# A change to a kernel

A Trainium2 kernel in raw Bass. Each change is traced through the code before it is run; then its result is given, and at the end why.

## The inputs

From the reference program:

~~~python
D_MODEL = 2048
BATCH = 1
SEQ = 256
DEPTH = 1
CHUNK = 64
EPS = 1e-6
ATTN_WIDTH = D_MODEL // 2
HEAD_DIM = 64
N_Q_HEADS = ATTN_WIDTH // HEAD_DIM
N_KV_HEADS = max(1, N_Q_HEADS // 8)
Q_PER_KV = N_Q_HEADS // N_KV_HEADS
WINDOW = 128
WINDOW_CHUNKS = max(1, WINDOW // CHUNK)
KEY_BLOCK = WINDOW_CHUNKS * CHUNK
RET_WIDTH = D_MODEL - ATTN_WIDTH
RET_HEAD_DIM = 256
N_RET_HEADS = RET_WIDTH // RET_HEAD_DIM
D_FF = 4 * D_MODEL
KV_WIDTH = N_KV_HEADS * HEAD_DIM
IN_COLS = ATTN_WIDTH + 2 * KV_WIDTH + 4 * RET_WIDTH
N_MOD = 6
kernel_name = "hybrid_swa_sink_retention_block"
_drawn_inputs = setup_inputs
def setup_inputs(seed: int = 0) -> dict:
    key = jax.random.key(seed)
    ks = jax.random.split(key, 16)
    f32 = jnp.float32
    nrm = lambda k, shape, s: jax.random.normal(k, shape, f32) * s
    return {
        "x": nrm(ks[0], (BATCH, SEQ, D_MODEL), 1.0),
        "c": nrm(ks[1], (BATCH, D_MODEL), 1.0),
        "w_ada": nrm(ks[2], (DEPTH, D_MODEL, N_MOD * D_MODEL), 0.5 * D_MODEL ** -0.5),
        "b_ada": nrm(ks[3], (DEPTH, N_MOD * D_MODEL), 0.01),
        "g_mix": 1.0 + nrm(ks[4], (DEPTH, D_MODEL), 0.02),
        "w_in": nrm(ks[5], (DEPTH, D_MODEL, IN_COLS), D_MODEL ** -0.5),
        "beta_attn": 1.0 + nrm(ks[6], (DEPTH, ATTN_WIDTH), 0.02),
        "sinks": nrm(ks[7], (DEPTH, N_Q_HEADS), 1.0),
        "g_ret": 1.0 + nrm(ks[8], (DEPTH, RET_WIDTH), 0.02),
        "w_out": nrm(ks[9], (DEPTH, D_MODEL, D_MODEL), D_MODEL ** -0.5),
        "g_ffn": 1.0 + nrm(ks[10], (DEPTH, D_MODEL), 0.02),
        "w1": nrm(ks[11], (DEPTH, D_MODEL, D_FF), D_MODEL ** -0.5),
        "w2": nrm(ks[12], (DEPTH, D_FF, D_MODEL), D_FF ** -0.5),
        "g_final": 1.0 + nrm(ks[13], (D_MODEL,), 0.02),
    }
def setup_inputs(seed=0):
    import zlib
    import numpy as np
    out = dict(_drawn_inputs(seed))
    spreads = {}
    factors = {'b_ada': 2.878,
     'g_mix': 5.408,
     'beta_attn': 25.723,
     'sinks': 8.0,
     'g_ret': 38.336,
     'g_ffn': 18.901,
     'g_final': 7.88}
    for name, (base, spread) in spreads.items():
        noise = np.random.default_rng([zlib.crc32(name.encode()), seed]).standard_normal(out[name].shape)
        drawn = base * np.exp(spread * noise) if base else spread * noise
        out[name] = __import__('jax').numpy.asarray(drawn.astype(out[name].dtype))
    for name, factor in factors.items():
        out[name] = (out[name] * factor).astype(out[name].dtype)
    return out
~~~

## The kernel

This version passes the check below. Parts that the changes do not touch are left out, as marked.

~~~python
from contextlib import ExitStack
import numpy as np
import concourse.bass as bass
from concourse import mybir
F32 = mybir.dt.float32
F32R = mybir.dt.float32r
ACT = mybir.ActivationFunctionType
ALU = mybir.AluOpType
AX_X = mybir.AxisListType.X
P = 128
D = 2048
T = 256
TT = T // P
KT = D // P
CHUNK = 64
HEAD = 64
# ... lines 17 to 21 left out
FF = 4 * D
EPS = 1e-6
G = 2048
STAGES = 4
SLOTS = 6
FEAT_COLS = 256
TOK_COLS = 512
STRIPS = D // TOK_COLS
# ... lines 30 to 49 left out
J_OR = J_OA + STRIPS
J_MLP = J_OR + STRIPS
# ... lines 52 to 57 left out
SUPER = FF // D
G_MLP = len(GROUPS)
F_JOBS = D // FEAT_COLS
T_GROUPS = 4
SH1, SC1, GT1, SH2, SC2, GT2 = (n * D for n in range(6))
MOD_UNITS = [(GT1, 1), (SC2, 0), (GT2, 1)]
ACC_OF = (None, 0, 1, 1, 0)
PRE = 5 * KT
# ... lines 66 to 82 left out
ITEM_OF_TILE = [i for i, item in enumerate(ITEMS) if item[0] == "tile"]
# ... lines 84 to 86 left out
V_MIX, V_FFN, V_BETA, V_GRET, V_C = 0, 16, 32, 40, 48
def key_count(t):
    return P * (t + 1)
def build(nc, x, c, w_ada, b_ada, g_mix, w_in, beta_attn, sinks, g_ret, w_out, g_ffn, w1, w2,
          g_final, consts, decay_in, out):
    with ExitStack() as ctx:
# ... lines 93 to 102 left out
        x_sb = sb("x_sb", [P, TT, D], F32, region(16))
        act_hl = sb("act_hl", [P, KT, 2 * T], F32R, region(32))
# ... lines 105 to 112 left out
        h2_T = sb("h2_T", [P, KT, T], F32, y_at)
        hid_hl = sb("hid_hl", [P, KT, 2 * T], F32R, y_at)
        stage_at = region(48)
        stage = sb("stage", [P, SLOTS, G], F32, stage_at)
        gate_rows = sb("gate_rows", [P, 2, D], F32, stage_at + STAGES * G * 4)
        w_hi = sb("w_hi", [P, 2, G], F32R, region(16))
        w_lo = sb("w_lo", [P, 2, G], F32R, region(16))
        acc = sb("acc", [P, 2, D], F32, region(16))
        r_at = region(16)
        q_T = sb("q_T", [P, PAIRS, T], F32, r_at)
        v_ret = sb("v_ret", [P, 2, TT, TOK_COLS], F32, r_at + 8192)
        f_acc = sb("f_acc", [P, TT, D], F32, r_at)
# ... lines 125 to 132 left out
        tmp = sb("tmp", [P, 2, T], F32, tmp_at)
# ... lines 134 to 137 left out
        small = sb("small", [P, 348], F32, region(348 / 256))
        assert place["at"] <= 229368
        vec_T = small[:, 0:64]
        scale1, shift1, scale2, shift2 = (small[:, 64 + 16 * n:80 + 16 * n] for n in range(4))
# ... lines 142 to 144 left out
        sq_sum = small[:, 208:216]
        rstd = small[:, 216:218]
        mean_sq = small[:, 218:220]
        mx = small[:, 220:224]
        nmax = small[:, 224:228]
        p_sum = small[:, 228:232]
        p_sink = small[:, 232:236]
        p_den = small[:, 236:240]
        p_inv = small[:, 240:244]
        bn6 = small[:, 244:292]
        bn2 = small[:, 292:308]
        gn_rstd = small[:, 308:316]
        d_sink = small[:, 316:320]
# ... lines 158 to 163 stand in the diff
        decay_loaded, gfin_loaded, out_stored = map(sem, ("decay_loaded", "gfin_loaded", "out_stored"))
        bias_loaded = [sem(f"bias_loaded{n}") for n in range(2)]
        stage_full = [sem(f"stage_full{n}") for n in range(SLOTS)]
        gate_rows_full = [sem(f"gate_rows_full{n}") for n in range(2)]
        hi_ready = sem("hi_ready")
        lo_ready = sem("lo_ready")
        group_used = sem("group_used")
        evacuated = sem("evacuated")
        cross_copied = sem("cross_copied")
        acc_zeroed, gate_rows_used, ones_set, inv_ready = map(
            sem, ("acc_zeroed", "gate_rows_used", "ones_set", "inv_ready"))
        vec_turned, vec_ready, mod_summed, mod_ready = map(sem, ("vec_turned", "vec_ready", "mod_summed", "mod_ready"))
        squares, normed, turned, turned_out = map(sem, ("squares", "normed", "turned", "turned_out"))
        h_ready, mod_hi, act_ready = map(sem, ("h_ready", "mod_hi", "act_ready"))
# ... lines 178 to 184 left out
        gate_spread, gate_copied, x_updated, hid_f32, hid_hi, hid_ready, act_out = map(
            sem, ("gate_spread", "gate_copied", "x_updated", "hid_f32", "hid_hi", "hid_ready", "act_out"))
        vec_step = sem("vec_step")
        out_ready = sem("out_ready")
        f_zeroed = sem("f_zeroed")
        var_ready, std_ready = map(sem, ("var_ready", "std_ready"))
        x_normed = sem("x_normed")
        rows_loaded, rows_summed = map(sem, ("rows_loaded", "rows_summed"))
        first_rows_done = sem("first_rows_done")
        tile_summed, tile_added, early_loaded, early_added, quarters_summed, quarters_copied = map(
            sem, ("tile_summed", "tile_added", "early_loaded", "early_added", "quarters_summed", "quarters_copied"))
        gained = sem("gained")
# ... lines 197 to 202 left out
        out_v = out[0].rearrange("(t p) n -> p t n", p=P)
# ... lines 204 to 227 left out
        def psum_of(j):
# ... lines 229 to 233 left out
            return ps_job[:, b[0], :].rearrange("p (k n) -> p k n", k=2) if len(b) == 1 else ps_job[:, b[0]:b[1] + 1, :]
        def result_of(j):
# ... lines 236 to 240 left out
            if kind == "wide":
                return qk_ret[:, (c0 - QR0) // P:(c0 - QR0) // P + 4, :]
            if c0 < GR0:
                return v_ret[:, (c0 - VR0) // TOK_COLS, :, :]
            return gate[:, :, c0 - GR0:c0 - GR0 + TOK_COLS]
        def pair_at(g, step):
# ... lines 247 to 252 stand in the diff
                if not isinstance(read, int) or read > 0:
                    sp.wait_ge(lo_ready, read)
                dst = stage[:, slot, 0:src.shape[1] * src.shape[2]].rearrange("p (k n) -> p k n", k=src.shape[1])
                sp.dma_start(dst, src).then_inc(stage_full[slot], 16)
            sources = [group_source(j, q) for j, q in GROUPS]
            for i, (what, n) in enumerate(ITEMS):
# ... lines 259 to 261 left out
                elif what == "tile" or what == "row":
                    k, c0 = n % KT, MOD_UNITS[n // KT - 3][0] if what == "tile" else SH2
                    src = w_ada[0, k * P:(k + 1) * P, c0:c0 + D].rearrange("p (a n) -> p a n", a=1)
                else:
                    src = sources[n]
                if SLOTS <= i < KT + SLOTS:
                    sp.wait_ge((tile_summed, tile_added)[i % 2], (i - SLOTS) // 2 + 1)
                load_group(src, i % SLOTS, READY[i - SLOTS] if i >= KT + SLOTS else 0)
                if (what, n) == ("group", G_OA + 3):
                    sp.wait_ge(pv_done, PAIRS)
                    sp.dma_start(decay[:, :, :], decay_in.rearrange("h p n -> p h n")).then_inc(decay_loaded, 16)
# ... lines 273 to 280 left out
            def w2_block(s, g0, with_ada):
                def job(n, n_static):
                    if with_ada:
                        sp.wait_ge(gate_rows_used, s * 4 + (3 + n_static))
                        rows = w_ada_v[:, bass.ds(s * 4 + (4 + n_static), 1), GT2:GT2 + D].rearrange("p a n -> p (a n)")
                        sp.dma_start(gate_rows[:, n_static % 2, :], rows).then_inc(gate_rows_full[n_static % 2], 16)
# ... lines 287 to 296 left out
            def load_gate_rows(m):
                if m >= 2:
                    sp.wait_ge(gate_rows_used, m - 1)
                else:
                    sp.wait_ge(lo_ready, READY[-1])
                sp.dma_start(gate_rows[:, m % 2, :], w_ada[0, m * P:(m + 1) * P, GT2:GT2 + D]).then_inc(gate_rows_full[m % 2], 16)
# ... lines 303 to 306 left out
            load_gate_rows(2)
            load_gate_rows(3)
            w1_block(0, G_MLP, 2)
            with sp.Fori(0, SUPER - 1) as s:
                w2_block(s, G_MLP + 16 + s * 32, True)
# ... lines 312 to 324 stand in the diff
            zeroed, biased = 0, [0, 0]
            def load_bias(dst, col, a):
                pool.dma_start(dst, b_ada[0:1, col:col + dst.shape[1]]).then_inc(bias_loaded[a], 16)
                biased[a] += 1
            def zero(a):
                nonlocal zeroed
                nc.gpsimd.memset(acc[:, a, :], 0.0).then_inc(acc_zeroed, 1)
                zeroed += 1
                pool.wait_ge(acc_zeroed, zeroed)
            for n in range(STRIPS):
# ... lines 335 to 342 left out
            def start_sum(u):
                col, a = MOD_UNITS[u]
                if col == GT2:
                    pool.wait_ge(gate_spread, STRIPS)
# ... lines 347 to 357 left out
            pool.wait_ge(mod_ready, 5)
            pool.dma_start(acc[:, 0, :], g_final.rearrange("(a n) -> a n", a=1).to_broadcast([P, D])).then_inc(gfin_loaded, 16)
            pool.wait_ge(squares, 2 + 2 * STRIPS)
            pool.wait_ge(act_ready, len(CHUNKS) + KT // 2)
            nc.gpsimd.memset(f_acc[:, :, :], 0.0).then_inc(f_zeroed, 1)
        @block.scalar
        def _(act):
# ... lines 365 to 376 left out
            def root(dst, src, n):
                act.wait_ge(var_ready, n)
                nc.scalar.activation(dst, src, ACT.Sqrt).then_inc(std_ready, 1)
            root(std, mean_sq, 1)
            def copy_normed(rounds):
                for r in rounds:
                    act.wait_ge(turned, r + 1)
                    nc.scalar.activation(xn_T[:, 2 * r:2 * r + 2, :], ps[:, r % 4, :].rearrange("p (k n) -> p k n", k=2),
                                         ACT.Copy).then_inc(turned_out, 1)
            copy_normed(range(4))
            def round_group(g, slot, ring, i_fill, width=G):
                act.wait_ge(stage_full[slot], 16 * i_fill)
                if not isinstance(g, int) or g >= 2:
                    act.wait_ge(group_used, g - 1)
                nc.scalar.activation(w_hi[:, ring, 0:width], stage[:, slot, 0:width], ACT.Copy).then_inc(hi_ready, 1)
# ... lines 392 to 397 left out
            def modulate(k0, n):
                for k in range(k0, k0 + n):
                    nc.scalar.activation(xn_T[:, k, :], xn_T[:, k, :], ACT.Identity,
                                         bias=shift1[:, k:k + 1], scale=scale1[:, k:k + 1]).then_inc(h_ready, 1)
            def modulated_head(k0, n):
                act.wait_ge(h_ready, k0 + n)
                nc.scalar.activation(act_hl[:, k0:k0 + n, 0:T], xn_T[:, k0:k0 + n, :], ACT.Copy).then_inc(mod_hi, 1)
            static_group(0)
            act.wait_ge(squares, 2)
            def modulate_segment(seg):
                act.wait_ge(mod_ready, seg + 1)
# ... lines 409 to 413 left out
            static_group(1)
            copy_normed(range(4, 8))
            def copy_gate(n, spread):
                act.wait_ge(gate_spread, spread)
                if spread > 1:
# ... lines 419 to 431 stand in the diff
            def keep_half(j):
                act.wait_ge(group_used, LAST_GROUP[j] + 1)
                if JOBS[j][1] == GR0:
                    act.wait_ge(act_ready, CHUNKS_BEFORE[2])
                nc.scalar.activation(result_of(j), psum_of(j), ACT.Copy).then_inc(evacuated, 1)
            def keep_attn_part(j):
                c0 = JOBS[j][1]
                act.wait_ge(group_used, LAST_GROUP[j] + 1)
                act.wait_ge(evacuated, j)
                act.wait_ge(qk_done, RET_HEADS)
                nc.scalar.activation(y_part[:, :, c0:c0 + TOK_COLS], psum_of(j), ACT.Copy).then_inc(evacuated, 1)
            def exps(b):
                act.wait_ge(logits_ready, b + 1)
                for t in range(TT):
                    nk, at = key_count(t), 256 * t
                    for e in range(2):
                        s = slice(at + e * nk, at + (e + 1) * nk)
                        i = 2 * t + e
                        nc.scalar.activation(probs[b % 2][:, s], probs[b % 2][:, s], ACT.Exp, bias=nmax[:, i:i + 1], accum_out=p_sum[:, i:i + 1]).then_inc(exp_done, 1)
# ... lines 451 to 459 left out
            def copy_probs_T(b):
# ... lines 461 to 463 left out
                nc.scalar.activation(probs_T[:, 256:768], ps[:, 2, :], ACT.Copy).then_inc(probs_T_ready, 1)
                nc.scalar.activation(probs_T[:, 0:256], ps[:, 3, 0:256], ACT.Copy).then_inc(probs_T_ready, 1)
            def attention_head(b):
                act.wait_ge(pv_done, b + 1)
                if b == 0:
                    act.wait_ge(group_used, G_B)
                nc.scalar.activation(act_hl[:, b, 0:T], ps[:, 3, 256:512], ACT.Copy, scale=vec_T[:, V_BETA + b:V_BETA + b + 1]).then_inc(att_hi, 1)
            def retention_head(h):
# ... lines 472 to 474 left out
                for e in range(2):
                    k = 2 * h + e
                    nc.scalar.activation(act_hl[:, PAIRS + k, 0:T], ps[:, h, e * T:(e + 1) * T], ACT.Copy,
                                         scale=vec_T[:, V_GRET + k:V_GRET + k + 1]).then_inc(ret_hi, 1)
            for g, (j, q) in enumerate(GROUPS):
# ... lines 480 to 487 left out
                if g - 2 == LAST_GROUP[J_V]:
                    act.wait_ge(evacuated, J_V)
                    act.wait_ge(group_used, LAST_GROUP[J_V] + 1)
                    nc.scalar.activation(result_of(J_V), psum_of(J_V), ACT.Copy).then_inc(evacuated, 1)
# ... lines 492 to 495 left out
                if g == G_B + 3:
                    act.wait_ge(kv_spread, 2)
                    nc.scalar.activation(k_dup[:, :, :], ps[:, 0, :].rearrange("p (k n) -> p k n", k=2), ACT.Copy,
                                         scale=float(HEAD) ** -0.5).then_inc(scaled_keys, 1)
# ... lines 500 to 505 left out
                if g in (LAST_GROUP[J_BGR] + 3, LAST_GROUP[J_BGR + 1] + 3):
                    n = (g - LAST_GROUP[J_BGR] - 3) // 2
                    act.wait_ge(evacuated, J_BGR + n + 1)
                    cols = slice(n * TOK_COLS, (n + 1) * TOK_COLS)
                    nc.scalar.activation(gate[:, :, cols], gate[:, :, cols], ACT.Silu).then_inc(gate_silu, 1)
                if g == G_OA + 4:
                    root(gn_std, gn_var, 2)
                if g in (G_OA + 6, G_OA + 7):
                    retention_head(2 * (g - G_OA - 6))
                    retention_head(2 * (g - G_OA - 6) + 1)
                if j > J_OR and q == 1:
                    row_squares(j - 1 - J_OR, v_ret[:, 0, 0, :])
# ... lines 518 to 530 stand in the diff
                return FILLS[u % STAGES] + (g0 - G_MLP + u) // STAGES + 1
            def hidden_cross(n, used, pair):
                if isinstance(n, int) and n == 0:
                    act.wait_ge(x_updated, TT * STRIPS)
                else:
                    act.wait_ge(hid_ready, n)
                copy_cross(used, pair)
            def hidden_head(n, k0):
                act.wait_ge(hid_f32, n + 1)
                nc.scalar.activation(hid_hl[:, bass.ds(k0, 2), 0:T], tmp[:, :, :], ACT.Copy).then_inc(hid_hi, 1)
            PB = J_MLP % 2
            def w1_first(n0, g0, fill0, after_w2):
# ... lines 543 to 549 left out
            def w1_two(n0, g0, fill0, m):
                for u in range(4):
                    jj, q = u // 2, u % 2
                    round_group(g0 + 4 + u + m * 4, u % STAGES, q, fill0(u) + 1 + m)
                    if q == 0:
                        hidden_cross(n0 + 1 + jj + m * 2, g0 + 4 + 2 * jj + m * 4, (PB + 1 + jj) % 2)
                    else:
                        hidden_head(n0 + 1 + jj + m * 2, m * 4 + 2 + 2 * jj)
            def w1_rest(n0, g0, fill0):
                with act.Fori(0, F_JOBS // 2 - 1) as m:
                    w1_two(n0, g0, fill0, m)
# ... lines 561 to 567 stand in the diff
                        if jj == 0 and q == 0:
                            hidden_cross(n_last, g0, (PB + 1) % 2)
# ... lines 570 to 580 stand in the diff
                g1 = G_MLP + 32 + s * 32
                fill1 = lambda u: fills(G_MLP + 32, u) + s * 8
                n1 = 8 + s * 8
                w1_first(n1, g1, fill1, True)
# ... lines 585 to 599 stand in the diff
            pe.wait_ge(cst_loaded, 16)
            nc.tensor.transpose(ps[:, 0, 0:64], vec_rows[:, :], ident[0:64, 0:64]).then_inc(vec_turned, 1)
            def turn_normed(rounds):
                for r in rounds:
                    if r == 0:
                        pe.wait_ge(vec_ready, 1)
                    if r >= 4:
                        pe.wait_ge(turned_out, r - 3)
                    for e in range(2):
                        for t in range(TT):
                            k = 2 * r + e
                            last = nc.tensor.matmul(ps[:, r % 4, e * T + t * P:e * T + (t + 1) * P], x_sb[:, t, k * P:(k + 1) * P],
                                                    diag[:, t, :], start=True, stop=True)
                    last.then_inc(turned, 1)
            def sum_early(k):
                item = ITEM_OF_TILE[k]
                pe.wait_ge(stage_full[item % SLOTS], 16 * (item // SLOTS + 1))
# ... lines 617 to 629 left out
            pe.wait_ge(normed, 1)
# ... lines 631 to 682 left out
            def wide_group(k0, ring, bank, first_group, last_group):
                for k in range(4):
                    a_hi, a_lo = act_hl[:, k0 + k, 0:T], act_hl[:, k0 + k, T:2 * T]
# ... lines 686 to 697 left out
            def token_group(src, k0, ring, pair, first_group, last_group, rows_first=False, half_turn=False):
                steps = [(k, t) for t in range(TT) for k in range(4)] if rows_first else [(k, t) for k in range(4) for t in range(TT)]
                for k, t in steps:
                        o = ps_job[:, 2 * pair + t, :]
                        a_hi = src[:, k0 + k, t * P:(t + 1) * P]
                        a_lo = src[:, k0 + k, T + t * P:T + (t + 1) * P]
                        wh = w_hi[:, ring, k * TOK_COLS:(k + 1) * TOK_COLS]
                        wl = w_lo[:, ring, k * TOK_COLS:(k + 1) * TOK_COLS]
                        nc.tensor.matmul(o, a_hi, wh, start=first_group and k == 0, stop=False)
                        nc.tensor.matmul(o, a_hi, wl, start=False, stop=False)
                        last = nc.tensor.matmul(o, a_lo, wh, start=False, stop=last_group and k == 3)
                        if half_turn and (k, t) == (0, TT - 1):
                            pe.wait_ge(quarters_copied, 2)
                            turn_quarters(ps[:, 2, :], 4)
                        if rows_first and (k, t) == (3, 0):
                            last.then_inc(first_rows_done, 1)
                last.then_inc(group_used, 1)
# ... lines 715 to 795 left out
            def spread_gate(n, bank):
                nc.tensor.matmul(ps[:, bank, :], ones[:, :], acc[:, 1, n * 512:(n + 1) * 512], start=True, stop=True).then_inc(gate_spread, 1)
            for g, (j, q) in enumerate(GROUPS):
# ... lines 799 to 849 left out
                if j >= J_OR - 1 and j < J_MLP - 1 and q == 1:
                    n = j + 1 - J_OR
                    if n == 0:
                        pe.wait_ge(ret_ready, 2 * RET_HEADS)
                        pe.wait_ge(lo_ready, READY[ITEM_OF_TILE[4 * KT - 1]])
                    if n >= 2:
                        pe.wait_ge(gate_copied, n - 1)
                    spread_gate(n, n % 2)
            PB = J_MLP % 2
            turn_rows()
            pe.wait_ge(lo_ready, READY[ITEM_OF_TILE[5 * KT - 1]])
            sum_mod(0, 3)
            for r in range(4):
                if r == 2:
                    pe.wait_ge(mod_ready, 5)
                turn_second(r)
            for r in range(8):
                if r % 4 == 0:
                    pe.wait_ge(lo_ready, PRE + 1 + G_MLP + r // 4)
                if r == 0:
                    pe.wait_ge(evacuated, J_MLP - 1)
                pe.wait_ge(act_ready, len(CHUNKS) + r + 1)
                for kt in (2 * r, 2 * r + 1):
                    last = feature_tile(kt, r // 4, PB)
                if r % 4 == 3:
                    last.then_inc(group_used, 1)
                if r < 4:
                    turn_second(r + 4)
            def w1_job(g, j, jj):
                for q in range(2):
                    u = 2 * jj + q
                    pe.wait_ge(lo_ready, PRE + 1 + u + g)
                    if q == 0:
                        pe.wait_ge(evacuated, j - 1 + jj)
                    feature_group(8 * q, u % 2, (PB + jj) % 2)
            def w1_block(g0, j0, m0=0):
# ... lines 886 to 893 stand in the diff
                            pe.wait_ge(evacuated, j0 + jj - 1)
                        if jj == 0 and q == 0:
# ... lines 896 to 915 stand in the diff
            def link(ins):
                steps[0] += 1
                ins.then_inc(vec_step, 1)
                dve.wait_ge(vec_step, steps[0])
            dve.wait_ge(vec_turned, 1)
            nc.vector.tensor_copy(vec_T, ps[:, 0, 0:64]).then_inc(vec_ready, 1)
            dve.wait_ge(vec_ready, 1)
            def sum_tile(n):
                a, k, item, cols = ACC_OF[n // KT], n % KT, ITEM_OF_TILE[n], tile_width(n)
                dve.wait_ge(stage_full[item % SLOTS], 16 * (item // SLOTS + 1))
                if k:
                    dve.wait_ge(lo_ready, READY[item] - 1)
                else:
                    dve.wait_ge(bias_loaded[a], BIASES[n // KT])
                nc.vector.scalar_tensor_tensor(out=acc[:, a, 0:cols], in0=stage[:, item % SLOTS, 0:cols], scalar=vec_T[:, V_C + k:V_C + k + 1],
                                               in1=acc[:, a, 0:cols], op0=ALU.mult, op1=ALU.add).then_inc(lo_ready, 1)
            def add_rows(b):
# ... lines 933 to 935 left out
                nc.vector.tensor_tensor(rows[:, :], rows[:, :], ps[:, 2, :], ALU.add).then_inc(lo_ready, 2)
            def row_norm(total, roots):
                nc.vector.tensor_scalar(mean_sq, total, 1.0 / D, EPS, ALU.mult, ALU.add).then_inc(var_ready, 1)
                dve.wait_ge(std_ready, roots)
                link(nc.vector.reciprocal(rstd, std))
                return refine(rstd, mean_sq, newton[:, 0:2])
            def refine(r, v, step):
                link(nc.vector.tensor_tensor(step, r, r, ALU.mult))
                link(nc.vector.scalar_tensor_tensor(out=step, in0=step, scalar=-0.5, in1=v, op0=ALU.mult, op1=ALU.mult))
                return nc.vector.scalar_tensor_tensor(out=r, in0=step, scalar=1.5, in1=r, op0=ALU.add, op1=ALU.mult)
            def make_diag():
# ... lines 947 to 950 left out
                last.then_inc(normed, 1)
# ... lines 952 to 1083 left out
            def gated_strip(part, n, spread):
                s = slice(n * 512, (n + 1) * 512)
                dve.wait_ge(gate_copied, spread)
                gate_n = tmp.rearrange("p a n -> p (a n)")
                steps[0] += 1
                for t in range(TT):
                    last = nc.vector.tensor_tensor(part[:, t, s], part[:, t, s], gate_n, ALU.mult)
                    if t == 0:
                        last.then_inc(vec_step, 1)
                link(last)
                link(nc.vector.tensor_tensor(x_sb[:, :, s], x_sb[:, :, s], part[:, :, s], ALU.add))
            def add_residual(part, n, j, pair, used, rows=None):
                s = slice(n * 512, (n + 1) * 512)
                gate_n = tmp.rearrange("p a n -> p (a n)")
                if rows is None:
                    dve.wait_ge(group_used, used)
                else:
                    dve.wait_ge(first_rows_done, rows)
                steps[0] += 1
                nc.vector.tensor_tensor(part[:, 0, s], ps_job[:, 2 * pair, :], gate_n, ALU.mult).then_inc(vec_step, 1)
                if rows is not None:
                    dve.wait_ge(vec_step, steps[0])
                    nc.vector.tensor_tensor(x_sb[:, 0, s], x_sb[:, 0, s], part[:, 0, s], ALU.add).then_inc(x_updated, 1)
                    dve.wait_ge(group_used, used)
                nc.vector.tensor_tensor(part[:, 1, s], ps_job[:, 2 * pair + 1, :], gate_n, ALU.mult).then_inc(evacuated, 1)
                if rows is None:
                    dve.wait_ge(vec_step, steps[0])
                    nc.vector.tensor_tensor(x_sb[:, 0, s], x_sb[:, 0, s], part[:, 0, s], ALU.add).then_inc(x_updated, 1)
                dve.wait_ge(evacuated, j + 1)
                nc.vector.tensor_tensor(x_sb[:, 1, s], x_sb[:, 1, s], part[:, 1, s], ALU.add).then_inc(x_updated, 1)
            def add_projected(n, j, pair):
                s = slice(n * 512, (n + 1) * 512)
                gate_n = tmp.rearrange("p a n -> p (a n)")
# ... lines 1117 to 1129 left out
            def take_out(j):
                kind, c0, k0, nk = JOBS[j]
                pair = j % 2
# ... lines 1133 to 1143 left out
            for g, (j, q) in enumerate(GROUPS):
# ... lines 1145 to 1177 left out
                if g == G_OA + 2:
                    dve.wait_ge(decay_loaded, 16)
                    for h in range(RET_HEADS):
                        dve.wait_ge(qk_done, h + 1)
                        nc.vector.tensor_tensor(decay[:, h, :], ps[:, h, 0:384], decay[:, h, :], ALU.mult).then_inc(qk_decayed, 1)
                if g == G_OA + 3:
                    group_stats()
                if g in (G_OA + 4, G_OA + 5):
                    group_norm(2 * (g - G_OA - 4))
                    group_norm(2 * (g - G_OA - 4) + 1)
                if g in (G_OA + 6, G_OA + 7):
                    retention_tail(2 * (g - G_OA - 6))
# ... lines 1190 to 1200 stand in the diff
                    last = nc.vector.tensor_scalar(xn2[:, t, s], x_sb[:, t, s], rstd[:, t:t + 1], None, ALU.mult)
                    if t == 0:
                        steps[0] += 1
                        last.then_inc(vec_step, 1)
# ... lines 1205 to 1210 stand in the diff
                nc.vector.tensor_tensor(act_hl[:, ks, T:2 * T], h2_T[:, ks, :], act_hl[:, ks, 0:T].bitcast(F32),
                                        ALU.subtract).then_inc(act_ready, 1)
            normalise_quarter(0)
            dve.wait_ge(mod_summed, 5)
            nc.vector.tensor_copy(shift2, ps[:, 2, 0:KT]).then_inc(mod_ready, 1)
            nc.vector.scalar_tensor_tensor(out=scale2, in0=ps[:, 3, 0:KT], scalar=1.0, in1=vec_T[:, V_FFN:V_FFN + KT],
                                           op0=ALU.add, op1=ALU.mult).then_inc(mod_ready, 1)
# ... lines 1218 to 1224 left out
            PB = J_MLP % 2
            def hidden(n, crossed, j_done, pair):
                sum_cross(tmp[:, :, :], pair, crossed)
                dve.wait_ge(evacuated, j_done)
                nc.vector.scalar_tensor_tensor(out=tmp[:, :, :], in0=tmp[:, :, :], scalar=0.0, in1=tmp[:, :, :],
                                               op0=ALU.max, op1=ALU.mult).then_inc(hid_f32, 1)
            def hidden_tail(n, k0):
                dve.wait_ge(hid_hi, n + 1)
                nc.vector.tensor_tensor(hid_hl[:, bass.ds(k0, 2), T:2 * T], tmp[:, :, :], hid_hl[:, bass.ds(k0, 2), 0:T].bitcast(F32),
                                        ALU.subtract).then_inc(hid_ready, 1)
            def add_strip(jj, used, pair):
                s = slice(jj * 512, (jj + 1) * 512)
                dve.wait_ge(group_used, used)
                dve.wait_ge(f_zeroed, 1)
                nc.vector.tensor_tensor(f_acc[:, :, s], f_acc[:, :, s], ps_job[:, 2 * pair:2 * pair + 2, :], ALU.add).then_inc(evacuated, 1)
            def sum_gate_rows(slot, k, fill, summed):
# ... lines 1241 to 1243 left out
                else:
                    dve.wait_ge(gate_rows_used, summed)
                nc.vector.scalar_tensor_tensor(out=acc[:, 1, :], in0=gate_rows[:, slot, :], scalar=vec_T[:, bass.ds(V_C + k, 1)],
                                               in1=acc[:, 1, :], op0=ALU.mult, op1=ALU.add).then_inc(gate_rows_used, 1)
# ... lines 1248 to 1263 left out
            def w1_first(n0, g0, j0, after_w2):
                for u in range(4):
# ... lines 1266 to 1269 left out
                    if u == 2:
                        hidden(n0, 1 + n0, j0 + 1, PB)
# ... lines 1272 to 1275 left out
            def apply_gain(n):
                cols = slice(n * 512, (n + 1) * 512)
                dve.wait_ge(gfin_loaded, 16)
                dve.wait_ge(x_updated, TT * (STRIPS + n + 1))
                for t in range(TT):
                    last = nc.vector.tensor_tensor(f_acc[:, t, cols], x_sb[:, t, cols], acc[:, 0, cols], ALU.mult)
                    if t == 0:
                        steps[0] += 1
# ... lines 1284 to 1290 stand in the diff
                        if not last and q == 2:
                            sum_gate_rows(jj % 2, s * 4 + (4 + jj), s * 2 + (3 + jj // 2), s * 4 + (4 + jj))
                        if jj == 0 and q == 0:
                            hidden(n_last, 1 + n_last, j0, (PB + 1) % 2)
                        if jj == 0 and q == 1:
                            hidden_tail(n_last, KT - 2)
                        if jj > 0 and q == 0:
                            if last:
                                add_residual(f_acc, jj - 1, j0 + jj - 1, (PB + jj - 1) % 2, g0 + 4 * jj)
                            else:
                                add_strip(jj - 1, g0 + 4 * jj, (PB + jj - 1) % 2)
                        if last and jj > 0 and q == 1:
                            apply_gain(jj - 1)
                        if last and q == 3:
                            gated_strip(f_acc, jj, STRIPS + jj + 1)
            w1_first(0, G_MLP, J_MLP, False)
            w1_two(0, G_MLP, J_MLP, 0, True)
            w1_rest(0, G_MLP, J_MLP, 1)
            with dve.Fori(0, SUPER - 1) as s:
                w2_block(G_MLP + 16 + s * 32, J_MLP + 8 + s * 12, 7 + s * 8, False, s)
                w1_first(8 + s * 8, G_MLP + 32 + s * 32, J_MLP + 12 + s * 12, True)
# ... lines 1312 to 1329 stand in the diff
    consts = np.zeros((P, P + 384), np.float32)
    consts[:, 0:P] = np.eye(P)
    for t in range(TT):
        q = tok[t * P:(t + 1) * P, None]
        k = tok[None, 0:P * (t + 1)]
# ... lines 1335 to 1356 left out
~~~

## The check

Each version is built for the chip and then run in the instruction-level simulator with its race detector on. The run must end, and the outputs must be finite and agree with the reference within bounds. A version can fail by a data race, a semaphore race, a deadlock, NaN or inf, wrong values, a read of memory that it has not written, or a refusal by the build. The simulator fills memory that was never written with NaN and refuses most reads of bytes that still belong to an earlier tile.

## Change 1, to the kernel above

~~~diff
--- before.py
+++ after.py
@@ -158,6 +158,8 @@
         gn_var, gn_std = small[:, 320:328], small[:, 328:336]
         std = small[:, 336:338]
         newton = small[:, 338:346]
+        part_mean = small[:, 346:348]
+        last_squares = sq_sum.rearrange("p (t n) -> p t n", t=TT)[:, :, STRIPS - 1]
         ps_job = ctx.enter_context(nc.psum_tensor("ps_job", [P, 4, 512], F32))
         ps = ctx.enter_context(nc.psum_tensor("ps", [P, 4, 512], F32))
         vec_loaded, x_loaded, cst_loaded, sinks_loaded = map(sem, ("vec_loaded", "x_loaded", "cst_loaded", "sinks_loaded"))
@@ -247,6 +249,12 @@
             b, odd = divmod(g - step - FIRST[J_BQ] - 1, 2)
             return b if not odd and 0 <= b < PAIRS else None
         block = ctx.enter_context(nc.Block())
+        def strip_weights(q):
+            if q < 2:
+                return tuple(act_hl[:, 8 * q + 4 * i:8 * q + 4 * i + 4, :].rearrange("p k n -> p (k n)") for i in range(2))
+            return w_hi[:, q - 2, :], w_lo[:, q - 2, :]
+        def strip_free(g, q):
+            return g if q < 2 else g + 9 + q
         @block.sync
         def _(sp):
             def load_group(src, slot, read):
@@ -312,13 +320,9 @@
                 w1_block(s + 1, G_MLP + 32 + s * 32)
             w2_block(SUPER - 1, G_MLP + 16 + (SUPER - 1) * 32, False)
             half = slice(0, D // 2)
-            sp.wait_ge(out_ready, 1)
-            sp.dma_start(out_v[:, 0, half], f_acc[:, 0, half]).then_inc(out_stored, 16)
-            for t in range(TT):
-                sp.wait_ge(out_ready, 3 + t)
-                if t:
-                    sp.wait_ge(act_out, 2)
-                sp.dma_start(out_v[:, t, D // 2:D], f_acc[:, t, D // 2:D]).then_inc(out_stored, 16)
+            for n, (t, cols) in enumerate([(0, half), (0, slice(D // 2, D)), (1, slice(D // 2, D))]):
+                sp.wait_ge(out_ready, n + 1)
+                sp.dma_start(out_v[:, t, cols], f_acc[:, t, cols]).then_inc(out_stored, 16)
             sp.wait_ge(out_stored, 16 * 2 * TT)
         @block.gpsimd
         def _(pool):
@@ -419,13 +423,19 @@
                     act.wait_ge(x_updated, TT * (spread - 1))
                 nc.scalar.activation(tmp.rearrange("p a n -> p (a n)"), ps[:, n % 2, :], ACT.Copy).then_inc(gate_copied, 1)
             squared = [TT]
-            def row_squares(n, junk):
+            def root_of_last(t):
+                act.wait_ge(squares, squared[0])
+                nc.scalar.activation(std[:, t:t + 1], last_squares[:, t:t + 1], ACT.Sqrt, scale=1.0 / D, bias=part_mean[:, t:t + 1]).then_inc(std_ready, 1)
+            def row_squares(n, junk, roots=None):
                 for t in range(TT):
                     act.wait_ge(x_updated, squared[0] - TT + 1)
                     act.wait_ge(squares, squared[0])
                     nc.scalar.activation(junk, x_sb[:, t, n * 512:(n + 1) * 512], ACT.Square,
                                          accum_out=sq_sum[:, 4 * t + n:4 * t + n + 1]).then_inc(squares, 1)
                     squared[0] += 1
+                    if roots is not None:
+                        act.wait_ge(var_ready, roots)
+                        root_of_last(t)
             def copy_cross(used, pair):
                 act.wait_ge(group_used, used)
                 nc.scalar.activation(tmp[:, :, :], ps_job[:, 2 * pair:2 * pair + 2, T:2 * T], ACT.Copy).then_inc(cross_copied, 1)
@@ -518,13 +528,14 @@
                 if j >= J_OR and q == 1:
                     copy_gate(j - J_OR, j - J_OR + 1)
             static_group(G_MLP)
-            row_squares(STRIPS - 1, v_ret[:, 0, 0, :])
-            root(std, mean_sq, 3)
+            row_squares(STRIPS - 1, v_ret[:, 0, 0, :], 3)
             static_group(G_MLP + 1)
             act.wait_ge(mod_ready, 5)
             for k in range(KT):
                 if k % 2 == 0:
                     act.wait_ge(turned, 8 + k // 2 + 1)
+                if k == 1:
+                    continue
                 nc.scalar.activation(h2_T[:, k, :], ps[:, (k // 2) % 4, (k % 2) * T:(k % 2 + 1) * T], ACT.Identity,
                                      bias=shift2[:, k:k + 1], scale=scale2[:, k:k + 1]).then_inc(h_ready, 1)
             def fills(g0, u):
@@ -561,7 +572,7 @@
             w1_first(0, G_MLP, lambda u: fills(G_MLP, u), False)
             w1_rest(0, G_MLP, lambda u: fills(G_MLP, u))
             def w2_block(g0, fill0, n_last, last):
-                for jj in range(STRIPS):
+                for jj in range(STRIPS - 1 if last else STRIPS):
                     for q in range(T_GROUPS):
                         u = 4 * jj + q
                         round_group(g0 + u, u % STAGES, u % 2, fill0(q) + jj)
@@ -570,11 +581,18 @@
                         if jj == 0 and q == 1:
                             hidden_head(n_last, KT - 2)
                         if last and jj > 0 and q == 1:
-                            row_squares(jj - 1, act_hl[:, 0, :])
+                            row_squares(jj - 1, gate_rows[:, 0, 0:512])
                         if last and q == 2:
                             if jj == 0:
                                 act.wait_ge(hid_ready, n_last + 1)
                             copy_gate(jj, STRIPS + jj + 1)
+            def last_strip(g0, fill0):
+                for q in range(T_GROUPS):
+                    act.wait_ge(stage_full[q % STAGES], 16 * (fill0(q) + STRIPS - 1))
+                    act.wait_ge(group_used, strip_free(g0, q))
+                    nc.scalar.activation(strip_weights(q)[0], stage[:, q % STAGES, :], ACT.Copy).then_inc(hi_ready, 1)
+                row_squares(STRIPS - 2, gate_rows[:, 0, 0:512])
+                copy_gate(STRIPS - 1, 2 * STRIPS)
             with act.Fori(0, SUPER - 1) as s:
                 g0 = G_MLP + 16 + s * 32
                 w2_block(g0, lambda q: fills(G_MLP + 16, q) + s * 8, 7 + s * 8, False)
@@ -585,15 +603,13 @@
                 w1_rest(n1, g1, fill1)
             gl = G_MLP + 16 + 32 * (SUPER - 1)
             w2_block(gl, lambda q: fills(gl, q), 8 * SUPER - 1, True)
-            row_squares(STRIPS - 1, act_hl[:, 0, :])
-            root(std, mean_sq, 4)
-            act.wait_ge(normed, 2)
+            last_strip(gl, lambda q: fills(gl, q))
+            row_squares(STRIPS - 1, gate_rows[:, 0, 0:512], 4)
+            act.wait_ge(normed, 3)
             act.wait_ge(gained, STRIPS - 1)
             nc.scalar.activation(f_acc[:, 1, 0:D // 2], f_acc[:, 1, 0:D // 2], ACT.Copy, scale=rstd[:, 1:2]).then_inc(act_out, 1)
             act.wait_ge(act_out, 1)
             act.dma_start(out_v[:, 1, 0:D // 2], f_acc[:, 1, 0:D // 2]).then_inc(out_stored, 16)
-            third = slice(2 * TOK_COLS, 3 * TOK_COLS)
-            nc.scalar.activation(f_acc[:, 1, third], f_acc[:, 1, third], ACT.Copy, scale=rstd[:, 1:2]).then_inc(act_out, 1)
         @block.tensor
         def _(pe):
             pe.wait_ge(vec_loaded, 80)
@@ -886,8 +902,14 @@
                 with pe.Fori(m0, F_JOBS // 2) as m:
                     for jj in range(2):
                         w1_job(g0 + m * 4, j0 + m * 2, jj)
+            def gate_between(jj):
+                if jj == 0:
+                    pe.wait_ge(gate_rows_used, KT)
+                if jj >= 2:
+                    pe.wait_ge(gate_copied, STRIPS + jj - 1)
+                spread_gate(jj, jj % 2)
             def w2_block(g0, j0, blocks_done, last):
-                for jj in range(STRIPS):
+                for jj in range(STRIPS - 1 if last else STRIPS):
                     for q in range(T_GROUPS):
                         pe.wait_ge(lo_ready, PRE + 1 + 4 * jj + q + g0)
                         if q == 0:
@@ -896,20 +918,33 @@
                             pe.wait_ge(hid_ready, blocks_done - 1)
                         if jj == 0 and q == T_GROUPS - 1:
                             pe.wait_ge(hid_ready, blocks_done)
-                        token_group(hid_hl, 4 * q, q % 2, (PB + jj) % 2, q == 0, q == T_GROUPS - 1,
-                                    last and jj == STRIPS - 1 and q == T_GROUPS - 1)
+                        token_group(hid_hl, 4 * q, q % 2, (PB + jj) % 2, q == 0, q == T_GROUPS - 1)
                         if last and q == 0:
-                            if jj == 0:
-                                pe.wait_ge(gate_rows_used, KT)
-                            if jj >= 2:
-                                pe.wait_ge(gate_copied, STRIPS + jj - 1)
-                            spread_gate(jj, jj % 2)
+                            gate_between(jj)
+            def last_strip(g0, j0, pair):
+                pe.wait_ge(evacuated, j0 + STRIPS - 2)
+                for t in range(TT):
+                    for q in range(T_GROUPS):
+                        if t == 0:
+                            pe.wait_ge(lo_ready, PRE + 1 + 4 * (STRIPS - 1) + q + g0)
+                        w_h, w_l = strip_weights(q)
+                        for k in range(4):
+                            o, cols = ps_job[:, 2 * pair + t, :], slice(k * TOK_COLS, (k + 1) * TOK_COLS)
+                            a_hi = hid_hl[:, 4 * q + k, t * P:(t + 1) * P]
+                            a_lo = hid_hl[:, 4 * q + k, T + t * P:T + (t + 1) * P]
+                            nc.tensor.matmul(o, a_hi, w_h[:, cols], start=q == 0 and k == 0, stop=False)
+                            nc.tensor.matmul(o, a_hi, w_l[:, cols], start=False, stop=False)
+                            last = nc.tensor.matmul(o, a_lo, w_h[:, cols], start=False, stop=q == T_GROUPS - 1 and k == 3)
+                        if t == 0 and q == 0:
+                            gate_between(STRIPS - 1)
+                    last.then_inc(first_rows_done if t == 0 else group_used, 1)
             w1_job(G_MLP, J_MLP, 1)
             w1_block(G_MLP, J_MLP, 1)
             with pe.Fori(0, SUPER - 1) as s:
                 w2_block(G_MLP + 16 + s * 32, J_MLP + 8 + s * 12, 8 + s * 8, False)
                 w1_block(G_MLP + 32 + s * 32, J_MLP + 12 + s * 12)
             w2_block(G_MLP + 16 + 32 * (SUPER - 1), J_MLP + 8 + 12 * (SUPER - 1), 8 * SUPER, True)
+            last_strip(G_MLP + 16 + 32 * (SUPER - 1), J_MLP + 8 + 12 * (SUPER - 1), (PB + STRIPS - 1) % 2)
         @block.vector
         def _(dve):
             steps = [0]
@@ -1190,11 +1225,20 @@
                     retention_tail(2 * (g - G_OA - 6) + 1)
                 if j == J_MLP - 1 and q == 1:
                     gated_strip(y_part, STRIPS - 1, STRIPS)
+            def mean_so_far(squared):
+                dve.wait_ge(squares, squared)
+                link(nc.vector.tensor_reduce(bn2[:, 0:2], sq_sum.rearrange("p (t n) -> p t n", t=TT)[:, :, 0:STRIPS - 1], AX_X, ALU.add))
+                nc.vector.tensor_scalar(part_mean, bn2[:, 0:2], 1.0 / D, EPS, ALU.mult, ALU.add).then_inc(var_ready, 1)
             split_group(G_MLP, 0, 0, G_MLP + 1)
+            mean_so_far(2 * STRIPS)
             take_out(J_MLP - 1)
+            def last_mean(ts):
+                return nc.vector.scalar_tensor_tensor(out=mean_sq[:, ts], in0=last_squares[:, ts], scalar=1.0 / D, in1=part_mean[:, ts], op0=ALU.mult, op1=ALU.add)
             dve.wait_ge(squares, 2 + 2 * STRIPS)
-            link(nc.vector.tensor_reduce(bn2[:, 0:2], sq_sum.rearrange("p (t n) -> p t n", t=TT), AX_X, ALU.add))
-            link(row_norm(bn2[:, 0:2], 3))
+            link(last_mean(slice(0, TT)))
+            dve.wait_ge(std_ready, 2 + TT)
+            link(nc.vector.reciprocal(rstd, std))
+            link(refine(rstd, mean_sq, newton[:, 0:2]))
             def normalise_quarter(q):
                 s = slice(q * 512, (q + 1) * 512)
                 for t in range(TT):
@@ -1205,6 +1249,10 @@
                 last.then_inc(x_normed, 1)
             def split_hidden(r):
                 ks = slice(2 * r, 2 * r + 2)
+                if r == 0:
+                    dve.wait_ge(turned, 9)
+                    dve.wait_ge(mod_ready, 5)
+                    nc.vector.tensor_scalar(h2_T[:, 1, :], ps[:, 0, T:2 * T], scale2[:, 1:2], shift2[:, 1:2], ALU.mult, ALU.add).then_inc(h_ready, 1)
                 dve.wait_ge(h_ready, KT + 2 * r + 2)
                 nc.vector.tensor_copy(act_hl[:, ks, 0:T], h2_T[:, ks, :]).then_inc(mod_hi, 1)
                 dve.wait_ge(mod_hi, len(CHUNKS) + r + 1)
@@ -1284,7 +1332,7 @@
                         last.then_inc(vec_step, 1)
                 last.then_inc(gained, 1)
             def w2_block(g0, j0, n_last, last, s=None):
-                for jj in range(STRIPS):
+                for jj in range(STRIPS - 1 if last else STRIPS):
                     for q in range(T_GROUPS):
                         u = 4 * jj + q
                         split_group(g0 + u, u % STAGES, u % 2, g0 + u + 1)
@@ -1312,18 +1360,45 @@
                 w1_rest(8 + s * 8, G_MLP + 32 + s * 32, J_MLP + 12 + s * 12)
             gl, jl = G_MLP + 16 + 32 * (SUPER - 1), J_MLP + 8 + 12 * (SUPER - 1)
             w2_block(gl, jl, 8 * SUPER - 1, True)
-            add_residual(f_acc, STRIPS - 1, jl + 3, (PB + 3) % 2, gl + 16, 2)
-            dve.wait_ge(squares, 2 + 4 * STRIPS)
-            link(nc.vector.tensor_reduce(bn2[:, 0:2], sq_sum.rearrange("p (t n) -> p t n", t=TT), AX_X, ALU.add))
-            row_norm(bn2[:, 0:2], 4).then_inc(normed, 1)
-            dve.wait_ge(normed, 2)
-            dve.wait_ge(gained, STRIPS - 1)
+            def split_last(q):
+                w_h, w_l = strip_weights(q)
+                dve.wait_ge(hi_ready, gl + 13 + q)
+                dve.wait_ge(group_used, strip_free(gl, q))
+                nc.vector.tensor_tensor(w_l, stage[:, q % STAGES, :], w_h.bitcast(F32), ALU.subtract).then_inc(lo_ready, 1)
+            for q in range(T_GROUPS - 1):
+                split_last(q)
+            add_residual(f_acc, STRIPS - 2, jl + STRIPS - 2, (PB + STRIPS - 2) % 2, gl + 4 * (STRIPS - 1))
+            split_last(T_GROUPS - 1)
+            apply_gain(STRIPS - 2)
+            gated_strip(f_acc, STRIPS - 1, 2 * STRIPS)
+            mean_so_far(2 + 4 * STRIPS - TT)
             half, third, fourth = slice(0, D // 2), slice(2 * TOK_COLS, 3 * TOK_COLS), slice(3 * TOK_COLS, D)
-            nc.vector.tensor_scalar(f_acc[:, 0, half], f_acc[:, 0, half], rstd[:, 0:1], None, ALU.mult).then_inc(out_ready, 1)
-            nc.vector.tensor_scalar(f_acc[:, 0, third], f_acc[:, 0, third], rstd[:, 0:1], None, ALU.mult).then_inc(out_ready, 1)
+            gate_n = tmp.rearrange("p a n -> p (a n)")
+            def finish_rows(t):
+                if t == 0:
+                    dve.wait_ge(first_rows_done, 2)
+                else:
+                    dve.wait_ge(group_used, gl + 4 * (STRIPS - 1) + 1)
+                link(nc.vector.tensor_tensor(f_acc[:, t, fourth], ps_job[:, 2 * ((PB + STRIPS - 1) % 2) + t, :], gate_n, ALU.mult))
+                nc.vector.tensor_tensor(x_sb[:, t, fourth], x_sb[:, t, fourth], f_acc[:, t, fourth], ALU.add).then_inc(x_updated, 1)
+                dve.wait_ge(squares, 2 + 4 * STRIPS - TT + t + 1)
+                ts = slice(t, t + 1)
+                link(last_mean(ts))
+                dve.wait_ge(std_ready, 2 + TT + t + 1)
+                link(nc.vector.reciprocal(rstd[:, ts], std[:, ts]))
+                refine(rstd[:, ts], mean_sq[:, ts], newton[:, ts]).then_inc(normed, 1)
+                dve.wait_ge(normed, t + 2)
+                dve.wait_ge(gained, STRIPS - 1)
+                if t == 0:
+                    nc.vector.tensor_scalar(f_acc[:, 0, half], f_acc[:, 0, half], rstd[:, ts], None, ALU.mult).then_inc(out_ready, 1)
+                steps[0] += 1
+                nc.vector.tensor_scalar(f_acc[:, t, third], f_acc[:, t, third], rstd[:, ts], None, ALU.mult).then_inc(vec_step, 1)
+                dve.wait_ge(x_updated, 2 * TT * STRIPS - 1 + t)
+                dve.wait_ge(vec_step, steps[0])
+                nc.vector.scalar_tensor_tensor(out=f_acc[:, t, fourth], in0=x_sb[:, t, fourth], scalar=rstd[:, ts],
+                                               in1=acc[:, 0, fourth], op0=ALU.mult, op1=ALU.mult).then_inc(out_ready, 1)
             for t in range(TT):
-                nc.vector.scalar_tensor_tensor(out=f_acc[:, t, fourth], in0=x_sb[:, t, fourth], scalar=rstd[:, t:t + 1],
-                                               in1=acc[:, 0, fourth], op0=ALU.mult, op1=ALU.mult).then_inc(out_ready, 1)
+                finish_rows(t)
 _INS = ["x", "c", "w_ada", "b_ada", "g_mix", "w_in", "beta_attn", "sinks", "g_ret", "w_out", "g_ffn", "w1", "w2", "g_final"]
 def shape_constants():
     tok = np.arange(T)
~~~

### Trace

1. Hunks in order.
 - `part_mean` takes `small[:, 346:348]`; `last_squares` is a strided view of `sq_sum`.
 - `strip_weights` and `strip_free` place the last strip's split weights in `act_hl` or `w_hi`/`w_lo`.
 - SP issues three stores, waiting on `out_ready` 1, 2, 3.
 - `row_squares` gains `roots`, and `root_of_last` writes `std`.
 - ACT skips `k == 1` of the `h2_T` loop.
 - ACT's `w2_block` stops a strip early, squares into `gate_rows`, and gains `last_strip`.
 - PE gains `gate_between` and a row-major `last_strip`.
 - DVE gains `mean_so_far`, `last_mean`, the `h2_T[:, 1, :]` write, `split_last` and `finish_rows`.

2. Names and sizes. `newton` ends at column 346 and `small` has 348, so `part_mean` fits. `last_squares` picks columns 3 and 7, which is where `4 * t + n` with n=3 writes. `act_hl[:, 8q+4i : +4, :]` is 4 × 512 = 2048 = G elements, in F32R like `w_hi`. Shapes agree with `stage[:, q, :]`.

3. Is `act_hl` free when the weights land in it? Its last readers are the final `w1` groups, up to index gl−1. ACT waits `group_used >= strip_free(g0, q)` = gl for q=0,1, so groups 0..gl−1 are done. For q=2 the target is ring 0, last read by group gl+10, and the wait is gl+11. For q=3 it is ring 1, group gl+11, wait gl+12. Closed by `strip_free`.

4. Counters of the last strip. ACT's earlier groups bring `hi_ready` to gl+12; `split_last(q)` waits gl+13+q. PE waits `lo_ready` at `PRE + 1 + 12 + q + g0`, the old formula with jj=3. `stage_full` waits `fill0(q) + 3`, as `fill0(q) + jj` did. `group_used` rises once, to gl+13, and `finish_rows(1)` waits `gl + 12 + 1`. `first_rows_done` is awaited at 2, the value the removed `add_residual(..., 2)` used. PE's `evacuated` wait is j0+2, the old j0+jj−1. The counts fit.

5. Junk in `gate_rows[:, 0, 0:512]`. Its last reader is `sum_gate_rows`. PE's `gate_between(0)` waits `gate_rows_used, KT` before `spread_gate`, and ACT's `copy_gate(0, 5)` waits for that spread before `row_squares(0, ...)` at jj=1. So the rows are finished with.

6. Mean before the last strip. Squares start at 2 and gain two per strip: `mean_so_far(8)` sees strips 0..2 of the mixer. ACT does strip 2 at j=J_MLP−1, q=1, ahead of `static_group(G_MLP)`, which DVE's `split_group` waits on, so there is no cycle. The second call waits 2+16−2 = 16. The last strip's squares need `x_updated` 7 (or 15), which DVE gives only after the linked reduce, so the reduce and the column-3 writes do not overlap.

7. Roots. `var_ready` goes 1, 2 (group norm), 3, 4 through `mean_so_far`, matching `roots` 3 and 4. `std_ready` stands at 2, then 4 after the first pair; DVE waits `2 + TT` = 4, then 5 and 6. `finish_rows(0)` raises `x_updated` to 15; ACT waits `squared − TT + 1` = 16−1 = 15, squares to 17, and DVE waits 17. For t=1 these are 16 and 18. `normed` reaches 2 then 3; ACT waits 3, DVE t+2. `out_ready` gives 1, 2, 3 for the three stores. Four stores make 64 = 16·2·TT. The tail holds.

8. Gate for strip 3: `copy_gate(3, 8)` waits `x_updated` 14, reached by `add_residual(f_acc, 2, ...)`, so `tmp` is free. `gated_strip` waits `gate_copied` 8, and `finish_rows` follows it on DVE. Fine.

9. Now the `k == 1` hand-over. ACT: `if k == 1: continue`, then `h2_T[:, k, :] ... .then_inc(h_ready, 1)` for k=0,2,3,... DVE in `split_hidden(0)`: waits `turned, 9` and `mod_ready, 5`, then `tensor_scalar(h2_T[:, 1, :], ps[:, 0, T:2 * T], ...).then_inc(h_ready, 1)`, then `dve.wait_ge(h_ready, KT + 2 * r + 2)` = KT+2, then `tensor_copy(act_hl[:, ks, 0:T], h2_T[:, ks, :])` with ks = 0:2. Operands are legal: one PSUM input, two `[P, 1]` fp32 scalars, SBUF output.

10. Which increments can bring `h_ready` from KT to KT+2? Two engines now feed it. ACT gives k=0, then k=2 after `turned` 10; nothing in ACT's loop before k=2 waits for DVE's k=1. PE's `turn_second(0)` and `turn_second(1)` both stand before its `mod_ready, 5` wait at r=2, so `turned` 10 can already be there. The set {k=0, k=2} therefore meets KT+2 as well as {k=0, k=1}.
 In the former case DVE's copy reads `h2_T[:, 1, :]` while its own `tensor_scalar` may still be unlanded. That the write was issued earlier on the same engine does not help: the Trainium skill's VectorE page says the DRAIN does not make a same-engine read-after-write safe. No `link` stands between the two.

11. Does the wait at r=1 behave the same? No: KT+4 is met by ACT's 0, 2, 3 plus DVE's 1, which DVE's `mod_hi` wait at r=0 covers. Its data k=2,3 is landed.

12. Elsewhere the same kernel orders a counter shared by engines: `keep_attn_part` has `act.wait_ge(evacuated, j)` before its own increment, and DVE's `add_projected` follows in turn. `h_ready` has no such step here.

13. A second doubt on the same lines: ACT at k=0 reads `ps[:, 0, 0:T]` and DVE reads `ps[:, 0, T:2 * T]`, both released by `turned` 9 and `mod_ready` 5. That is one bank and all quadrants, unordered. The Trainium skill's PSUM page states that ScalarE and VectorE reads of one bank × quadrant collide even on disjoint columns. Whether the simulator's detector counts two reads is not shown by the printed lines. The refill of bank 0 by `turn_second(4)` comes after `act_ready` for r=0, which follows the awaited `h_ready`.

14. Weighing. The last-strip rework and the row norms close by their counts. The fault is the hand-over of `h2_T[:, 1, :]`: the wait `h_ready >= KT + 2` can be met by ACT's k=2 in place of DVE's k=1. This holds in the program's ordering, independent of measured times. The bank sharing in step 13 is a possible earlier report as a data race, but it involves only reads. The forecast is a semaphore race on `h_ready`, with a data race the next likeliest.

Verdict before the run: it fails with a semaphore race (chance of passing: 13 in 100).

### Result

The version failed with a data race.

~~~text
PsumBankConflict: PSUM bank conflict (core 0): DVE READ(ps) and the earlier Activation READ(ps) both use PSUM bank 4, partitions 0-31, and nothing orders them: the earlier instruction is Activation instruction #235 and engine DVE is only synchronized with Activation instructions through #233.
Prior Instruction I-1261 : ACT Activation wait:S[turned]>=9 out=[dt.float32@h2_T_58_set:[[4096, 128], [1, 256]]] in=[dt.float32@ps_set:[[2048, 128], [1, 256]], dt.float32@small_79_set+112:[[348, 128], [1, 1]], dt.float32@small_79_set+96:[[348, 128], [1, 1]], 0] func=ActivationFunctionType.Identity  update:S[h_ready]++1
Current Instruction I-6437 : DVE TensorScalarPtr wait:S[mod_ready]>=5 out=[dt.float32@h2_T_58_set+256:[[4096, 128], [1, 256]]] in=[dt.float32@ps_set+256:[[2048, 128], [1, 256]], dt.float32@small_79_set+97:[[348, 128], [1, 1]], dt.float32@small_79_set+113:[[348, 128], [1, 1]]] op0=AluOpType.mult reverse0=False op1=AluOpType.add reverse1=False apply_transpose=False is_tensor_scalar_addr=False is_scalar_tensor_tensor=False is_tensor_tensor_scan=False negate_second_output=False  update:S[h_ready]++1
~~~

## Trying a fix

Step 13 names this fault: I-1261 is ACT's k=0 read, I-6437 DVE's k=1 read, both bank 4. DVE must wait for ACT's `h_ready` KT+1. Step 10's race remains behind it, so ACT must hold k=2 until KT+2; this keeps every other `h_ready` count.

~~~diff
--- before.py
+++ after.py
@@ -536,4 +536,5 @@
                     act.wait_ge(turned, 8 + k // 2 + 1)
                 if k == 1:
+                    act.wait_ge(h_ready, KT + 2)
                     continue
                 nc.scalar.activation(h2_T[:, k, :], ps[:, (k // 2) % 4, (k % 2) * T:(k % 2 + 1) * T], ACT.Identity,
@@ -1252,4 +1253,5 @@
                 if r == 0:
                     dve.wait_ge(turned, 9)
+                    dve.wait_ge(h_ready, KT + 1)
                     dve.wait_ge(mod_ready, 5)
                     nc.vector.tensor_scalar(h2_T[:, 1, :], ps[:, 0, T:2 * T], scale2[:, 1:2], shift2[:, 1:2], ALU.mult, ALU.add).then_inc(h_ready, 1)
~~~

Only ACT's k=0 can bring `h_ready` to KT+1 and only DVE's k=1 to KT+2, so the two reads are ordered and the copy waits for its own data. ACT now waits on DVE, but DVE needs only k=0 there, so no cycle is visible. The left-out calls of `split_hidden` and the reworked last strip, not yet reached by the check, carry the remaining risk. Chance of passing: 80 in 100.

The patched version passed the check.

The run confirms that the patched program passes; it was not run on a chip. The patch cures the bank conflict and keeps `h2_T[:, 1, :]` on DVE. It gives up two overlaps: the two reads of bank 0, which have to go, and ACT's k=2 with DVE's k=1. A `link` on DVE's write and ACT-only `h_ready` counts could keep the second. Neither wait was tested alone.

## Why change 1 failed

The deciding rule is on the Trainium skill's PSUM page: two engines must not be in one bank and quadrant at once, reads against reads included, even on disjoint columns. `turned` 9 comes from PE and `mod_ready` 5 from DVE's own instructions, so neither orders ACT's k=0 read. Before the change ACT alone read these banks for `h2_T`, in its own queue order.

A chip can be harmed: the page measured ScalarE reads against VectorE reads raising `PSUM_COLLISION` and mostly returning wrong data when they overlap. Whether these two overlap in time was not run.

The trace in hindsight. Step 14 went wrong, after step 13 had found the exact pair. Step 13 left open "Whether the simulator's detector counts two reads is not shown", and step 14 discounted the conflict because "it involves only reads". The page cited in step 13 includes reads against reads, so that was no ground for the discount.

The ranking was also backwards. Both faults are a lack of order in the program: no printed edge orders the two reads, and none orders ACT's k=2 increment against DVE's k=1 increment. But DVE's read of `ps` stands before its wait for KT+2, so the bank conflict is the fault that DVE reaches first.

Step 10's reading of the code holds, but no run showed that second fault: the first stopped at the bank conflict. In the patched version DVE's increment follows KT+1 and ACT's k=2 follows KT+2, so any increment that a wait did not count comes after those that it counted. The counts of steps 3, 6 and 7 hold.

To carry over. When a change hands part of one PSUM bank to a second engine in the same 32-partition quadrant, look for a wait that orders the two engines' accesses, even if both only read disjoint columns. A producer's semaphore that releases both readers orders neither against the other.
